# A change to a kernel

A Trainium2 kernel in Tile. Each change is traced through the code before it is run; then its result is given, and at the end why.

## The inputs

From the reference program:

~~~python
D_MODEL = 1024
BATCH = 1
SEQ = 256
DEPTH = 2
GRID_W = 64
CTX_LEN = 256
N_MIXERS = 3
HEAD_DIM = 64
ROPE_BASE = 10000.0
ROPE_PAIRS_PER_AXIS = HEAD_DIM // 4
Q_BLOCK = 128
NORM_EPS = 1e-6
NEG_INF = -1e30
DIFF_HEADS = D_MODEL // (2 * HEAD_DIM)
NA_HEADS = D_MODEL // HEAD_DIM
NA_KH_MAX = 8
NA_KW = 16
SWA_HEADS = D_MODEL // HEAD_DIM
SWA_KV_HEADS = SWA_HEADS // 4
SWA_WINDOW = 128
D_FF = 2816
CONV_W = 3
N_LAYERS_A = (DEPTH + N_MIXERS - 1) // N_MIXERS
N_LAYERS_B = (DEPTH + N_MIXERS - 2) // N_MIXERS
N_LAYERS_C = (DEPTH + N_MIXERS - 3) // N_MIXERS
N_BRANCH = 4
BRANCH_WIDTH = D_MODEL // N_BRANCH
NSA_HEADS = BRANCH_WIDTH // HEAD_DIM
NSA_CMP_LEN = 32
NSA_CMP_STRIDE = 16
NSA_CMP_HIDDEN = 2 * HEAD_DIM
NSA_SEL_LEN = 64
NSA_N_SEL = 16
NSA_WINDOW = 512
NSA_FORCE_BONUS = 1.0e4
POOL_WINDOWS = (2, 4, 8, 16)
POOL_GROUP = BRANCH_WIDTH // len(POOL_WINDOWS)
CONV_WIDTH = 3
FOX_HEADS = BRANCH_WIDTH // HEAD_DIM
ROPE_THETA = 500000.0
ROPE_DIM = HEAD_DIM // 4
def setup_inputs(seed=0):
    out = dict(first_inputs(seed))
    for name, value in second_inputs(seed + 1).items():
        if name != "x":
            out[name + "_2"] = value
    return out
def setup_inputs(seed=0):
    import zlib
    import numpy as np
    out = dict(_drawn_inputs(seed))
    spreads = {}
    factors = {'cmp_pos_2': 4.752, 'cmp_b1_2': 23.454, 'cmp_b2_2': 8.0}
    for name, (base, spread) in spreads.items():
        noise = np.random.default_rng([zlib.crc32(name.encode()), seed]).standard_normal(out[name].shape)
        drawn = base * np.exp(spread * noise) if base else spread * noise
        out[name] = __import__('jax').numpy.asarray(drawn.astype(out[name].dtype))
    for name, factor in factors.items():
        out[name] = (out[name] * factor).astype(out[name].dtype)
    return out
~~~

## The kernel

This version passes the check below. Parts that the changes do not touch are left out, as marked.

~~~python
import math
from contextlib import ExitStack
import numpy as np
import concourse.bass as bass
import concourse.tile as tile
from concourse import mybir
F32 = mybir.dt.float32
F32R = mybir.dt.float32r
AF = mybir.ActivationFunctionType
ALU = mybir.AluOpType
AX = mybir.AxisListType
PS = bass.MemoryType.PSUM
P = 128
D = 1024
KC = 8
T = 256
# ... lines 17 to 25 left out
ADAV = [(0, 5, k) for k in range(KC)] + [(1, v, k) for v in (0, 1, 2, 3, 4, 5) for k in range(KC)]
def _chunks(w, order):
    k, n = w.shape
    v = w.reshape(k // P, P, n // P, P).transpose(2, 1, 0, 3)
    return v[np.asarray(order)]
def _pairs(w, order):
    v = _chunks(w, order)
    n = v.shape[0]
    return v.reshape(n // 2, 2, P, -1).transpose(0, 2, 1, 3).reshape(n // 2, P, -1)
def _cols(v):
    v = np.asarray(v)
    v = v.reshape(v.shape[:-1] + (v.shape[-1] // P, P))
    return np.moveaxis(v, -1, 0)
class Pack:
    def __init__(self):
        self.off, self.parts, self.n = {}, [], 0
    def add(self, name, a):
        a = np.asarray(a, dtype=np.float32)
        a = a.reshape(P, -1)
        self.off[name] = (self.n, self.n + a.shape[1])
        self.parts.append(a)
        self.n += a.shape[1]
# ... lines 48 to 162 left out
def _layout_second(a, i):
    t1, wvs, mg, wb, wo, w1, w2, pw = [], [], [], [], [], [], [], []
    for l in range(DEPTH):
        w = i["w_in_2"][l]
        kc, vc, ks, vs, kw, vw = (w[:, 256 + 64 * j : 320 + 64 * j] for j in range(6))
        q, g, po, cv = w[:, 0:256], w[:, 640:652], w[:, 652:908], w[:, 908:1676]
        fq, fk, fv = w[:, 1676:1932], w[:, 1932:2188], w[:, 2188:2444]
        f, ga, me = w[:, 2444:2448][:, HORD], w[:, 2448:3472], w[:, 3472:]
        g = np.concatenate([g[:, 4 * j : 4 * j + 4][:, HORD] for j in range(3)], axis=1)
        tw = np.concatenate([kc, vc, ks, kw, kw, ks, q, fq, fk, po, cv, ga], axis=1)
        t1.append(_chunks(tw, range(tw.shape[1] // P)).reshape(-1, P, KC * P))
        vv = np.concatenate([vs, vw, fv, g, f], axis=1)
        wvs.append(vv.reshape(2, 4, P, 400).transpose(0, 2, 1, 3).reshape(2, P, 1600))
        mc = _chunks(me, range(32)).reshape(4, 8, P, KC * P)
        mg.append(mc.transpose(1, 2, 0, 3).reshape(8, P, 4, KC * P))
        b = i["w_branch_2"][l].reshape(4, 2, P, 8, P)
        wb.append(b.transpose(3, 2, 0, 1, 4).reshape(8, P, 1024))
        wo.append(_pairs(i["w_out_2"][l], range(8)))
        c1 = i["cmp_w1_2"][l].reshape(2, 32, 64, P)
        w1.append(c1.transpose(0, 2, 1, 3).reshape(P, 2, 2048).transpose(1, 0, 2))
        c2 = i["cmp_w2_2"][l]
        w2.append(np.concatenate([c2[0], c2[0], c2[1]], axis=1))
# ... lines 185 to 188 left out
        pw.append(z.transpose(1, 0, 2).reshape(P, 256))
    a["t1"], a["wvs"], a["mg"], a["wbr"] = np.stack(t1), np.stack(wvs), np.stack(mg), np.stack(wb)
    a["wo2"], a["cw1"] = np.stack(wo), np.stack(w1)
    a["cw2pw"] = np.concatenate([np.stack(w2), np.stack(pw)], axis=2)
class K:
# ... lines 194 to 197 left out
    def nm(self, s):
        self.uid += 1
        return f"{s}_{self.uid}"
    def pool(self, name, bufs=1, space=None):
# ... lines 202 to 204 left out
    def t(self, pool, shape, tag, dt=F32, bufs=None):
        kw = {} if bufs is None else {"bufs": bufs}
        return pool.tile(shape, dt, tag=tag, name=self.nm(tag), **kw)
# ... lines 208 to 212 left out
        self.ps = ctx.enter_context(self.pool("ps", space=PS))
# ... lines 214 to 223 left out
        nc.vector.memset(self.cs, 0.0)
        nc.scalar.activation(self.cs[:, :, 0:2], cc, AF.Silu)
        self.ada = [self.t(self.per, [P, 6, KC, 2], f"ada{l}") for l in range(DEPTH)]
        self.nA = [[self.t(self.per, [P, KC, 2], f"nA{l}{w}") for w in range(2)] for l in range(DEPTH)]
    def C(self, name):
        if name in self.co:
            a, b = self.co[name]
            return self.cst[:, a:b]
        a, b = self.co2[name]
        return self.cst2[:, a:b]
    def V(self, name):
        a, b = self.vo[name]
        return self.vec[:, a:b]
# ... lines 237 to 249 stand in the diff
        ps = self.sb()
        for _ in range(n):
            self.nc.tensor.matmul(ps[:, 0:T], z[:, 0:P], z, start=True, stop=True)
    def split(self, raw, n):
        nc = self.nc
        hi = self.t(self.st, [P, 1024], "whi", F32R, bufs=self.wb)
        lo = self.t(self.st, [P, 1024], "wlo", F32R, bufs=self.wb)
        nc.scalar.activation(hi[:, :n], raw, AF.Copy)
        self.nsplit += 1
        eng = nc.gpsimd if self.pool_every and self.nsplit % self.pool_every == 0 else nc.vector
        eng.tensor_tensor(lo[:, :n], raw, hi[:, :n].bitcast(F32), op=ALU.subtract)
        return hi, lo
    nsplit, pool_every = 0, 0
    wb = 4
    def wload(self, src, units):
# ... lines 265 to 268 left out
        for u in units:
            out.append(self.split(raw[:, o : o + u], u))
            o += u
        return out
    def mm3(self, ps, w, wsl, x, start, stop):
# ... lines 274 to 276 left out
        if self.plan or self.pin:
            self.tc.keep_in_program_order(first)
        nc.tensor.matmul(ps, wh, x[1], start=False, stop=False)
        nc.tensor.matmul(ps, wl, x[0], start=False, stop=stop)
# ... lines 281 to 288 left out
    def step(self):
        self.plan.pop(0)[1]()
# ... lines 291 to 295 left out
    def hilo(self, hi, lo, src, scale=None):
        nc = self.nc
        nc.scalar.activation(hi, src, AF.Copy)
        nc.vector.tensor_tensor(lo, src, hi.bitcast(F32), op=ALU.subtract)
    def ada_load(self, p, raw=None):
        if raw is None:
            raw = self.t(self.st, [P, 2048], "raw", bufs=3)
        self.nc.sync.dma_start(raw, self.i["ada"][p])
        return raw
    def ada_piece(self, p, raw=None):
        self.ada_columns(p, *self.ada_parts(p, raw))
    def ada_parts(self, p, raw=None):
        nc = self.nc
# ... lines 309 to 315 stand in the diff
                    ps[32 * j : 32 * j + 32, 0:256],
                    self.cs[:, 4 * r + j, :],
                    raw[:, 4 * r + j, :],
                    start=(r == 0),
                    stop=(r == 1),
                    tile_position=(0, 32 * j),
                )
# ... lines 323 to 328 stand in the diff
            nc.tensor.transpose(ps[:, 256 + P * v : 256 + P * v + P], part[:, v * P : (v + 1) * P], self.ident)
        (v0, k0), (v1, k1) = PIECES[p]
        ab = self.V("adab").rearrange("p (l v k) -> p l v k", l=DEPTH, v=6)[:, 0, v0 : v1 + 1, k0 : k1 + 1]
        dst = self.ada[0][:, v0 : v1 + 1, k0 : k1 + 1, :].rearrange("p v k c -> p (v k) c") if v0 == v1 else self.ada[0][:, v0 : v1 + 1, k0, :]
        ab = ab.rearrange("p v k -> p (v k)").rearrange("p (a o) -> p a o", o=1)
        col = self.t(self.nrm, [P, 2, 2], "acol", bufs=2)
        nc.vector.tensor_reduce(
            col, ps[:, 256:512].rearrange("p (v j i) -> p v i j", v=2, j=4)[:, :, 0:2, :], axis=AX.X, op=ALU.add
        )
        nc.vector.tensor_tensor(dst, col, ab.to_broadcast([P, 2, 2]), op=ALU.add)
        for v, k in PIECES[p]:
            self.ada_gain(0, v, k)
    def ada_gain(self, l, v, k):
# ... lines 342 to 347 left out
    def ada_steps(self, pool, n, after):
# ... lines 349 to 357 left out
        for _ in range(n):
# ... lines 359 to 373 left out
    def ada_vector(self, g):
        nc = self.nc
        l, v, _ = ADAV[g * KC]
# ... lines 377 to 391 left out
    def norm_add(self, s, x, gain=1.0):
        nc = self.nc
        if s["k"] == 0:
            s["acc"] = self.t(self.nrm, [P, T], "nacc" + s["tag"], bufs=1)
            nc.scalar.activation(s["acc"], x, AF.Square, scale=gain)
        else:
# ... lines 398 to 400 left out
            eng.tensor_tensor(s["acc"], s["acc"], sq, op=ALU.add)
        s["k"] += 1
    def norm_pairs(self, s, x, pool, pin=False):
        nc = self.nc
        for k in range(KC // 2):
            sq = self.t(pool, [P, 512], "p", bufs=4).rearrange("p (e t) -> p e t", e=2)
            first = nc.scalar.activation(sq, x[:, 2 * k : 2 * k + 2, :], AF.Square)
            if pin and k == 0:
                self.tc.keep_in_program_order(first)
# ... lines 410 to 413 left out
    def keep(self, ins):
        if self.ordered:
            self.tc.keep_in_program_order(ins)
    ordered = False
    def norm_mean(self, s):
        nc = self.nc
        ps = self.misc()
        ones = self.C("onesD")
        for t in range(2):
            o = ps[:, 2 * t : 2 * t + 2]
            parts = [s["pair"][:, e, :] for e in range(2)] if "pair" in s else [s["acc"]]
# ... lines 425 to 436 left out
    def norm_bcast(self, rstd):
        nc = self.nc
        ps = self.misc((P, T))
# ... lines 440 to 468 left out
        nc = self.nc
        z = self.t(pool, [P, 2, KC, T + 2], "v", F32R)
        self.fz = z[:, 0], z[:, 1]
        b = self.ada[l][:, 3, :, :]
        nc.scalar.activation(z[:, 0, :, T : T + 2], b, AF.Copy)
        nc.vector.tensor_tensor(z[:, 1, :, T : T + 2], b, z[:, 0, :, T : T + 2].bitcast(F32), op=ALU.subtract)
    def scale_fz(self, l, m):
        nc = self.nc
        x, a = self.xT[:, m, 0:T], self.nA[l][1][:, m, 0:1]
        hi, lo = self.fz[0][:, m, 0:T], self.fz[1][:, m, 0:T]
        nc.scalar.activation(hi, x, AF.Copy, scale=a)
        nc.vector.scalar_tensor_tensor(lo, x, a, hi.bitcast(F32), op0=ALU.mult, op1=ALU.subtract)
    def up_z(self, l, j, accs=None):
# ... lines 482 to 488 stand in the diff
    def up_z_late(self, l, js, late):
# ... lines 490 to 496 stand in the diff
        for ws, pss in res:
            for which in range(2):
                self.proj(pss[which], ws[which], self.fz[0], self.fz[1], T + 2, kcs=range(KC - late, KC))
        return res
    def ffn(self, l, halves, h_hi, h_lo, sts, mid=None, pre=(), bc=None):
        nc, i = self.nc, self.i
        n = T * len(halves)
        cw = self.V("fcw").rearrange("p (l t c) -> p l t c", l=DEPTH, t=3)
        cb = self.V("fcb").rearrange("p (l c) -> p l c", l=DEPTH)
        with self.pool(f"ffn{l}") as fp:
            def up(j, jj, ghi, glo, ws=None, groups=(halves,), pz=None):
                if ws is None:
                    ws = self.wload(i["up"][l, j], [1024, 1024])
                for gr in groups:
                    ns = len(gr)
                    m = T * ns
                    cols = slice(T * gr[0], T * gr[0] + m)
                    us = []
                    for which in range(2):
                        c = which * NF + j
                        if pz:
                            ps = self.t(self.nrm, [P, T], "nt", bufs=5)
                            shift = self.t(self.nrm, [P, 2], "nvar", bufs=2)
                            nc.vector.tensor_copy(shift, pz[which][:, T : T + 2])
# ... lines 521 to 527 stand in the diff
                        pv = ps.rearrange("p (s t) -> p s t", s=ns)
                        uv = u.rearrange("p (s t) -> p s t", s=ns)
                        nc.vector.scalar_tensor_tensor(
                            uv[:, :, 1:T], pv[:, :, 0 : T - 1], cw[:, l, 0, c : c + 1], uv[:, :, 1:T],
                            op0=ALU.mult, op1=ALU.add,
                        )
                        nc.vector.scalar_tensor_tensor(
                            uv[:, :, 0 : T - 1], pv[:, :, 1:T], cw[:, l, 2, c : c + 1], uv[:, :, 0 : T - 1],
                            op0=ALU.mult, op1=ALU.add,
                        )
                        us.append(u)
                    nc.scalar.activation(us[1], us[1], AF.Silu)
                    nc.gpsimd.tensor_tensor(us[0], us[0], us[1], op=ALU.mult)
                    self.hilo(ghi[:, jj, cols], glo[:, jj, cols], us[0])
                return us[0][:, 0:1]
# ... lines 543 to 549 stand in the diff
                    self.mm3(ps, w, slice(o * P, o * P + P), (ghi[:, kc, c], glo[:, kc, c]), kc == 0, kc == NFH - 1)
                for q, h in enumerate(gr):
                    c = slice(T * h, T * h + T)
                    nc.vector.scalar_tensor_tensor(
                        self.xT[:, m, c], ps[:, T * q : T * q + T], self.ada[l][:, 5, m, h : h + 1], self.xT[:, m, c],
                        op0=ALU.mult, op1=ALU.add,
                    )
                    if s == 1:
                        if l == 0:
                            self.norm_add(sts[h], self.xT[:, m, c])
                        else:
                            self.first_res(m)
            for s in range(2):
                ghi = self.t(fp, [P, NFH, n], "ghi", F32R)
                glo = self.t(fp, [P, NFH, n], "glo", F32R)
                first = 0
                if s == 0:
                    first = len(pre)
                    for j, (ws, pz) in enumerate(pre):
                        up(j, j, ghi, glo, ws, [(0,)], pz)
                    if len(halves) == 2:
                        held = [p[0] for p in pre]
                        for j in range(first, 2):
                            held.append(self.wload(i["up"][l, j], [1024, 1024]))
# ... lines 574 to 584 left out
                for m in range(8):
# ... lines 586 to 590 left out
                    if s == 1 and m >= 6 and len(halves) == 2:
                        late.append((ws, m))
# ... lines 593 to 608 left out
    def chain(self, n, l, w, h, st, hh, done=None):
        r = []
        def mean():
            self.ordered = True
            r.append(self.norm_rstd(st))
            self.ordered = False
        def rest():
# ... lines 616 to 620 left out
            if done is not None:
                done.append(bc)
        self.plan = [[n[0], mean], [n[1], rest]]
    def layer0(self):
        nc, i = self.nc, self.i
        with ExitStack() as cx:
# ... lines 627 to 647 left out
            ada_in(2)
            self.warm(14)
            hhi, hlo = self.new_h()
            v = self.t(hp, [P, 4128], "v")[:, 0:4096].rearrange("p (t e) -> p t e", t=4)
            def vacc(vps, kc, w, o, between=None):
                for e, (a, b) in enumerate(((0, 0), (0, 1), (1, 0))):
                    for (tt, hf), ps in vps.items():
                        c = slice(tt * P, tt * P + P)
                        f = slice(o + 512 * hf, o + 512 * hf + 512)
                        nc.tensor.matmul(
                            ps, (hhi, hlo)[a][:, kc, c], w[b][:, f], start=(kc == 0 and e == 0), stop=(kc == KC - 1 and e == 2)
                        )
                    if between and e == 0:
                        between()
# ... lines 662 to 668 stand in the diff
                self.norm_pairs(sts[0], self.xT[:, :, 0:T], hp)
                rstd = self.norm_rstd(sts[0])
                parts = self.ada_parts(0, ada[0])
                bcs[0] = self.norm_bcast(rstd)
                self.ada_columns(0, *parts)
                for kc in range(2):
                    hi = self.t(self.st, [P, 1024], "whi", F32R, bufs=self.wb)
                    lo = self.t(self.st, [P, 1024], "wlo", F32R, bufs=self.wb)
                    ws.append((hi, lo))
                    nc.scalar.activation(hi, avs[kc], AF.Copy)
                    tmp = self.t(self.nrm, [P, T], "nt", bufs=5)
                    A, B = self.nA[0][0][:, kc, 0:1], self.ada[0][:, 0, kc, 0:1]
                    h = hhi[:, kc, 0:T], hlo[:, kc, 0:T]
                    nc.vector.scalar_tensor_tensor(tmp, self.xT[:, kc, 0:T], A, bcs[0], op0=ALU.mult, op1=ALU.mult)
# ... lines 683 to 688 left out
            for kc in range(1, KC):
# ... lines 690 to 693 left out
                if kc > 1:
                    ws.append(self.split(avs[kc], 1024))
# ... lines 696 to 700 left out
                for j in (0, 1) if kc == 1 else (kc,):
# ... lines 702 to 706 left out
                    vacc({k: a for k, a in vps.items() if k[0] >= 2}, j, ws[j], 0)
            vout(vps)
# ... lines 709 to 725 left out
            fill = list(range(KC, len(PIECES)))
            def proj(h):
                ws = self.wload(i["aqk"][h], [1024, 1024])
                res = []
                for which in range(2):
                    ps = self.acc()
                    self.proj(ps, ws[which], hhi, hlo, 512)
                    raw = self.xT[:, which, :]
                    nc.scalar.activation(raw, ps, AF.Copy)
                    self.rope1(hp, raw[:, 0:256], rope)
                    res.append(self.scaled_split(hp, raw, "qk"[which], 512, 0.125 if which == 0 else 1.0))
# ... lines 737 to 739 left out
            vps = {(2, 0): self.sb(), (3, 0): self.sb()}
            for kc in range(KC):
                if kc % 4 == 0:
                    ws = self.wload(i["av1"][kc // 4], [1024, 1024])
                vacc(vps, kc, ws[kc % 4 // 2], 512 * (kc % 2))
            vout(vps, 1)
            def wo(half, m, gr, acc):
                k = T * len(gr)
                ps = acc((P, k))
                w, o = wos[half, m // 4][m % 4 // 2], 512 * (m % 2)
                for e in range(4):
                    c = slice(T * gr[0], T * gr[0] + k)
                    x = (ohi[:, 4 * half + e, c], olo[:, 4 * half + e, c])
                    self.mm3(ps, w, slice(o + e * P, o + e * P + P), x, e == 0, e == 3)
                for q, h in enumerate(gr):
                    c = slice(T * h, T * h + T)
                    nc.vector.scalar_tensor_tensor(
                        self.xT[:, m, c], ps[:, T * q : T * q + T], self.ada[0][:, 2, m, h : h + 1], self.xT[:, m, c],
                        op0=ALU.mult, op1=ALU.add,
                    )
                    if half:
                        self.norm_add(sts[h], self.xT[:, m, c])
                        if h == 0:
                            self.scale_fz(0, m)
# ... lines 764 to 769 stand in the diff
                if h < 7:
                    nxt = proj(h + 1)
                for _ in range((2,2,2,2,1,1,1,1)[h]):
                    self.ada_piece(fill.pop(0))
                if h == 6:
                    for hf in range(2):
                        c = slice(T * hf, T * hf + T)
                        nc.sync.dma_start(self.xT[:, 0:2, c], i["xin"][hf, :, 0:2, :])
                    wo_load(0, 1)
                    for m in (4, 5):
                        wo(0, m, (0, 1), self.acc)
                if h == 7:
                    for m in (6, 7):
                        wo(0, m, (0, 1), self.acc)
                    wo_load(0, 0)
                    for m in (2, 3, 0, 1):
                        wo(0, m, (0, 1), self.acc)
            self.pool_every = 0
            sts = [self.norm_new("xc"[h]) for h in range(2)]
            late = []
            self.new_fz(hp, 0)
            for u in range(2):
# ... lines 792 to 807 stand in the diff
        if self.stop == "l0a":
            return None
        st3 = [self.norm_new("xc"[h]) for h in range(2)]
        self.pool_every = 0
        nxt = []
        def mid(h):
            if not nxt:
                nxt.extend(self.new_h())
            if h == 0:
                self.chain((7, 5), 1, 0, 0, st3[0], nxt)
            else:
                self.chain((6, 3), 1, 0, 1, st3[1], nxt)
        self.ffn(0, (0, 1), hh[0], hh[1], st3, mid, pre, bc)
        self.pool_every = 2
        return nxt
    def proj_v(self, w_in, hhi, hlo, v):
        nc = self.nc
        for hf in range(2):
            ws = {}
            def part(tts):
                vps = {tt: self.acc() if tt < 2 else self.sb() for tt in tts}
                for kc in range(KC):
# ... lines 830 to 833 left out
                    for tt in tts:
                        c = slice(tt * P, tt * P + P)
                        self.mm3r(
                            vps[tt], (hhi[:, kc, c], hlo[:, kc, c]), (w[0][:, o : o + 512], w[1][:, o : o + 512]),
                            kc == 0, kc == KC - 1,
                        )
                for tt in tts:
                    nc.scalar.activation(v[:, tt, hf * 512 : hf * 512 + 512], vps[tt], AF.Copy)
# ... lines 842 to 847 left out
    def proj(self, ps, w, hhi, hlo, n, n0=0, kcs=range(KC)):
# ... lines 849 to 853 left out
    def layer1(self, hh):
        nc, i = self.nc, self.i
        with ExitStack() as cx:
# ... lines 857 to 862 left out
            def qk(h):
                ws = self.wload(i["bqk"][h], [1024, 1024])
                ps = self.acc((P, 256))
                self.proj(ps, ws[0], hhi, hlo, 256)
                q = self.scaled_split(hp, ps, "q", 256, 0.125)
                ps = self.acc()
                self.proj(ps, ws[1], hhi, hlo, 512)
                return q, self.scaled_split(hp, ps, "k", 512, 1.0)
            self.pool_every = 3
            nxt = qk(0)
            for h in range(8):
                q, k = nxt
                self.na_pair(hp, h, q, k, v, ohi, olo)
                if h < 7:
                    nxt = qk(h + 1)
            self.pool_every = 2
            st2 = self.norm_new("x")
            self.new_fz(hp, 1)
            for m2 in range(4):
# ... lines 882 to 888 stand in the diff
                    )
                    self.norm_add(st2, self.xT[:, m, 0:256])
                    self.scale_fz(1, m)
            hhi, hlo = self.new_h()
# ... lines 893 to 899 stand in the diff
            return None
        self.fst = [self.norm_new("x"), self.norm_new("c")]
        self.ffn(1, (0,), hhi, hlo, None, None, pre, bc)
    def na_pair(self, hp, h, q, k, v, ohi, olo):
        nc = self.nc
        bias = self.t(hp, [P, 2, 2, 256], "nab", bufs=2)
        nc.sync.dma_start(bias, self.i["nab"][h].rearrange("p (j b t) -> p j b t", j=2, b=2))
        pT = self.t(hp, [P, 2, 4, 256], "pT", bufs=2)
        for b in range(2):
            sps = self.scores(q, k, slice(b * P, b * P + P), slice(0, 512))
            for j in range(2):
                sp = sps[j]
                nc.vector.tensor_tensor(sp[:, 0:256], sp[:, 0:256], bias[:, j, b, :], op=ALU.add)
                nm = self.t(hp, [P, 4], "nm", bufs=4)
                nc.vector.tensor_reduce(nm[:, 0:1], sp, axis=AX.X, op=ALU.max, negate=True)
                p = self.t(hp, [P, 512], "p", bufs=4)
                nc.scalar.activation(p, sp, AF.Exp, bias=nm[:, 0:1], accum_out=nm[:, 1:2])
                nc.vector.reciprocal(nm[:, 2:3], nm[:, 1:2])
                nc.gpsimd.tensor_scalar(p, p, nm[:, 2:3], 0.0, op0=ALU.mult, op1=ALU.add)
                tp = self.misc()
# ... lines 920 to 922 left out
        o = self.misc((P, 256))
# ... lines 924 to 947 left out
    def mm3r(self, ps, x, w, start, stop):
        nc = self.nc
        first = nc.tensor.matmul(ps, x[0], w[0], start=start, stop=False)
        if self.plan or self.pin:
            self.tc.keep_in_program_order(first)
        nc.tensor.matmul(ps, x[0], w[1], start=False, stop=False)
        nc.tensor.matmul(ps, x[1], w[0], start=False, stop=stop)
        self.tick()
    def scaled_split(self, pool, src, tag, n, scale):
        nc = self.nc
        hi = self.t(pool, [P, n], tag + "hi", F32R, bufs=2)
        lo = self.t(pool, [P, n], tag + "lo", F32R, bufs=2)
        nc.scalar.activation(hi, src, AF.Copy, scale=scale)
        if scale == 1.0:
            nc.vector.tensor_tensor(lo, src, hi.bitcast(F32), op=ALU.subtract)
        else:
            nc.vector.scalar_tensor_tensor(lo, src, scale, hi.bitcast(F32), op0=ALU.mult, op1=ALU.subtract)
        return hi, lo
    def scores(self, q, k, qs, ks):
        sps = [self.sb() for _ in range(2)]
        n = ks.stop - ks.start
# ... lines 969 to 975 stand in the diff
        sw = self.t(pool, [P, 256], "sw", bufs=1)
        nc.vector.stream_shuffle(sw, x, [(j + 16) % 32 for j in range(32)])
        nc.gpsimd.tensor_tensor(sw, sw, tab[:, 1, :], op=ALU.mult)
        nc.vector.tensor_tensor(x, x, tab[:, 0, :], op=ALU.mult)
        nc.vector.tensor_tensor(x, x, sw, op=ALU.add)
    def diff_head(self, hp, h, q, k, v, nlam, ohi, olo):
        nc = self.nc
        o_ps = self.misc((P, 4, P))
        for g in range(2):
            nk = 512 if g == 0 else 256
            kt0 = 0 if g == 0 else 2
            nkt = nk // P
            aT = self.t(hp, [P, nkt, 256], f"aT{g}", bufs=1)
            for b in range(2):
# ... lines 990 to 992 left out
                sps = self.scores(q, k, slice(qt * P, qt * P + P), slice(512 - nk, 512))
                for j in range(2):
                    sp = sps[j]
                    nc.vector.tensor_reduce(nm[:, j : j + 1], sp[:, :nk], axis=AX.X, op=ALU.max, negate=True)
                    p = self.t(hp, [P, 512], "p", bufs=4)
                    nc.scalar.activation(
                        p[:, :nk], sp[:, :nk], AF.Exp, bias=nm[:, j : j + 1], accum_out=nm[:, 2 + j : 3 + j]
                    )
                    ps.append(p)
                nc.vector.reciprocal(nm[:, 4:6], nm[:, 2:4])
                nc.vector.tensor_tensor(nm[:, 5:6], nm[:, 5:6], nlam, op=ALU.mult)
                nc.gpsimd.tensor_scalar(ps[1][:, :nk], ps[1][:, :nk], nm[:, 5:6], 0.0, op0=ALU.mult, op1=ALU.add)
                nc.vector.scalar_tensor_tensor(
                    ps[0][:, :nk], ps[0][:, :nk], nm[:, 4:5], ps[1][:, :nk], op0=ALU.mult, op1=ALU.add
                )
                tp = self.misc()
                for t in range(nkt):
                    nc.tensor.transpose(tp[:, t * P : t * P + P], ps[0][:, t * P : t * P + P], self.ident)
                nc.scalar.activation(
                    aT[:, :, b * P : b * P + P], tp[:, :nk].rearrange("p (k t) -> p k t", k=nkt), AF.Copy
# ... lines 1013 to 1028 left out
        tp = self.misc()
# ... lines 1030 to 1047 left out
    def hybrid(self, l, st, ns_out):
# ... lines 1049 to 1072 left out
        def weights(c):
            if not queue:
                n = 2 if c < 24 else 1
                raw = t(self.st, [P, 2048], "raw", bufs=3)
                nc.sync.dma_start(
                    raw[:, : n * 1024].rearrange("p (c f) -> p c f", c=n),
                    i["t1"][l, c : c + n].rearrange("c p f -> p c f"),
                )
                queue.extend(raw[:, 1024 * e : 1024 * e + 1024] for e in range(n))
            return self.split(queue.pop(0), 1024)
        def chunk(c):
            w = weights(c)
            ps = self.acc((P, T))
            self.proj(ps, w, zhi, zlo, T)
            return ps
        def chunks_late(cs, late):
# ... lines 1089 to 1095 stand in the diff
            return pss
        def rope2(ps, which, tag):
            o = t(hp, [P, T], tag)
            sw = s1()
            nc.vector.stream_shuffle(sw, ps, [j + 8 if j < 8 else j - 8 if j < 16 else j for j in range(32)])
            nc.gpsimd.tensor_tensor(sw, sw, rt[:, 1, :], op=ALU.mult)
            if which == 0:
                nc.vector.scalar_tensor_tensor(o, ps, 0.125, rt[:, 0, :], op0=ALU.mult, op1=ALU.mult)
                nc.vector.scalar_tensor_tensor(o, sw, 0.125, o, op0=ALU.mult, op1=ALU.add)
            else:
                nc.vector.tensor_tensor(o, ps, rt[:, 0, :], op=ALU.mult)
                nc.gpsimd.tensor_tensor(o, o, sw, op=ALU.add)
            return o
        kvT = t(hp, [P, T + 16], "kvT")
        nc.gpsimd.memset(kvT[:, T : T + 16], 0.0)
        pss = chunks_late(range(3), 2)
        nc.vector.tensor_tensor(kvT[:, 0:T], pss[0], bc, op=ALU.mult)
# ... lines 1113 to 1119 stand in the diff
                kc = 4 * u + k
                w = ws[k // 2]
                c = slice(400 * (k % 2), 400 * (k % 2) + 400)
                for tt in range(2):
                    ts_ = slice(tt * P, tt * P + P)
                    self.mm3r(
                        vps[tt][:, 0:400], (zhi[:, kc, ts_], zlo[:, kc, ts_]), (w[0][:, c], w[1][:, c]), kc == 0, kc == KC - 1
                    )
        vs = t(ho, [P, 2, 400], "vs")
        for tt in range(2):
            nc.scalar.activation(vs[:, tt, :], vps[tt][:, 0:400], AF.Copy, scale=rstd[:, tt : tt + 1])
        kcT, vc = self.compress_out(l, hp, self.compress_in(l, hp, kvT), wcp)
        gate = t(hp, [P, 2, 12], "gate")
        nc.scalar.activation(gate, vs[:, :, 384:396], AF.Tanh, scale=0.5)
        nc.vector.tensor_scalar(gate, gate, 0.5, 0.5, op0=ALU.mult, op1=ALU.add)
        pT = {}
        for kind, ty in (("slc", 1), ("win", 2)):
            pT[kind] = t(hp, [P, 2, 4, T], "pT", bufs=2)
            for b in range(2):
                nk = P * (b + 1)
                sp = [self.sb((P, 2, T)) for _ in range(2)]
                for c in range(2):
# ... lines 1142 to 1148 stand in the diff
                    nc.vector.tensor_tensor(d, d, cm, op=ALU.add)
                self.softmax4(hp, sp, nk, b, pT[kind], gate[:, b, 4 * ty : 4 * ty + 4])
        pcT = t(hp, [P, 4, T], "big", bufs=4)[0:16]
        for b in range(2):
            self.cmp_probs(hp, q, kcT, b, gate, pcT)
        o_nsa = []
        for c in range(2):
            o = self.misc((P, T))
            for n, (kind, vcol) in enumerate((("slc", 0), ("win", 64))):
                for kt in range(2):
                    for j in range(2):
                        nc.tensor.matmul(
                            o[64 * j : 64 * j + 64, kt * P : T], vs[:, kt, vcol : vcol + 64],
                            pT[kind][:, kt, 2 * j + c, kt * P : T],
# ... lines 1163 to 1170 left out
            o_nsa.append(oT)
        self.pool_every = 2
        fq, fk = [], []
        for c in range(2):
            o = t(hp, [P, T], f"fq{c}")
            nc.vector.scalar_tensor_tensor(o, chunk(5 + c), 0.125, bc, op0=ALU.mult, op1=ALU.mult)
            fq.append(o)
        for c in range(2):
            o = t(hp, [P, T], f"fk{c}")
            nc.vector.tensor_tensor(o, chunk(7 + c), bc, op=ALU.mult)
            fk.append(o)
        cq, fm0, fm1 = self.forget(l, hp, vs)
        fT = t(hp, [P, 2, 4, T], "pT", bufs=2)
        for b in range(2):
            nk = P * (b + 1)
            fm = (fm0, fm1)[b]
            sp = [self.sb((P, 2, T)) for _ in range(2)]
# ... lines 1188 to 1194 stand in the diff
            self.softmax4(hp, sp, nk, b, fT, None)
        o_fox = []
        for c in range(2):
            o = self.misc((P, T))
            for kt in range(2):
                for j in range(2):
                    vcol = 128 + 64 * (2 * c + j)
                    nc.tensor.matmul(
                        o[64 * j : 64 * j + 64, kt * P : T], vs[:, kt, vcol : vcol + 64], fT[:, kt, 2 * j + c, kt * P : T],
                        start=(kt == 0), stop=(kt == 1), tile_position=(0, 64 * j),
                    )
            oT = t(ho, [P, T], f"ofox{c}")
            nc.scalar.activation(oT, o, AF.Copy)
            o_fox.append(oT)
        pls = []
        icnt = C("icnt").rearrange("p (c t) -> p c t", c=2)
        for c in range(2):
# ... lines 1212 to 1229 left out
            pls.append(pl)
# ... lines 1231 to 1233 left out
        for c in range(2):
            o = s1()
            nc.vector.tensor_tensor(o, chunk(11 + c), bc, op=ALU.mult)
            cxs.append(o)
        for c in range(2):
            o = s1()
            nc.vector.tensor_tensor(o, chunk(13 + c), bc, op=ALU.mult)
            cbs.append(o)
        for c in range(2):
# ... lines 1243 to 1252 left out
            o_conv.append(y)
        o_pool = []
        for c, pl in enumerate(pls):
            ps = self.misc((P, T))
# ... lines 1257 to 1259 left out
            o_pool.append(o)
# ... lines 1261 to 1277 left out
        if l == 0:
            for kc in range(KC):
                x = self.xT[:, kc, 0:T]
                self.tc.keep_in_program_order(
                    nc.gpsimd.tensor_scalar(x, x, V("nout")[:, kc : kc + 1], 0.0, op0=ALU.mult, op1=ALU.add)
                )
                self.tc.keep_in_program_order(nc.gpsimd.tensor_tensor(x, x, b1, op=ALU.mult))
        ha.close()
        self.pool_every = 0
        hp = cx.enter_context(self.pool(f"hb{l}"))
        ahi = t(hp, [P, KC, T], "ahi", F32R)
        alo = t(hp, [P, KC, T], "alo", F32R)
        for n in range(8):
            (wb,) = self.wload(i["wbr"][l, n], [1024])
            wm = []
            for e in range(2):
# ... lines 1294 to 1300 stand in the diff
                nc.scalar.activation(m, m, AF.Tanh, scale=0.5)
                pb = self.misc((P, T))
                for c in range(2):
                    self.mm3(
                        pb, wb, slice((2 * b + c) * P, (2 * b + c) * P + P), (ghi[:, 2 * b + c, :], glo[:, 2 * b + c, :]),
                        c == 0, c == 1,
                    )
                dst = acc if b == 0 else m
                nc.vector.scalar_tensor_tensor(dst, m, 1.0, pb, op0=ALU.add, op1=ALU.mult)
                if b:
                    nc.gpsimd.tensor_tensor(acc, acc, m, op=ALU.add)
            nc.scalar.activation(ahi[:, n, :], acc, AF.Copy, scale=0.5)
            nc.vector.scalar_tensor_tensor(
                alo[:, n, :], acc, 0.5, ahi[:, n, :].bitcast(F32), op0=ALU.mult, op1=ALU.subtract
            )
        if l == 0:
            self.new_z(1)
        for m2 in range(4):
# ... lines 1319 to 1325 stand in the diff
                if l == 0:
                    self.scale_z(1, m)
                self.norm_add(ns_out, x)
                if l == 1 and self.stop != "h1":
                    self.final_chunk(m)
        cx.close()
    def compress_in(self, l, hp, kvT):
        nc, t, V = self.nc, self.t, self.V
        blk = t(hp, [P, 32, 32], "big", bufs=4)
        nc.gpsimd.memset(blk, 0.0)
        pos = V("pos").rearrange("p (l i o) -> p l i o", l=DEPTH, o=1)
        for a in range(2):
            for kv in range(2):
# ... lines 1339 to 1345 left out
        ps = self.misc()
        raws = [t(hp, [P, 2048], "pT", bufs=2) for _ in range(2)]
# ... lines 1348 to 1360 left out
    def compress_out(self, l, hp, part, wcp):
        nc, t, V, C = self.nc, self.t, self.V, self.C
        ps2 = self.misc()
# ... lines 1364 to 1373 left out
        ps3 = self.misc()
# ... lines 1375 to 1391 left out
    def softmax4(self, hp, sp, nk, b, pT, gate):
        nc, t = self.nc, self.t
        nm = t(hp, [P, 16], "nm4", bufs=3)
        for j in range(2):
            nc.vector.tensor_reduce(nm[:, 2 * j : 2 * j + 2], sp[j][:, :, :nk], axis=AX.X, op=ALU.max, negate=True)
        p = t(hp, [P, 4, T], "big", bufs=4)
        for hd in range(4):
            nc.scalar.activation(
                p[:, hd, :nk], sp[hd // 2][:, hd % 2, :nk], AF.Exp, bias=nm[:, hd : hd + 1], accum_out=nm[:, 4 + hd : 5 + hd]
# ... lines 1401 to 1404 left out
        for hd in range(4):
            nc.gpsimd.tensor_scalar(p[:, hd, :nk], p[:, hd, :nk], nm[:, 8 + hd : 9 + hd], 0.0, op0=ALU.mult, op1=ALU.add)
        for kt in range(nk // P):
            tp = self.misc((P, 4, P))
# ... lines 1409 to 1411 left out
    def cmp_probs(self, hp, q, kcT, b, gate, pcT):
        nc, t, C = self.nc, self.t, self.C
        ps = self.sb((P, 2, 2, 16))
# ... lines 1415 to 1432 left out
        tp = self.misc((16, 4, P))
# ... lines 1434 to 1436 left out
    def forget(self, l, hp, vs):
# ... lines 1438 to 1450 left out
        ps = self.misc()
# ... lines 1452 to 1457 left out
        fm0 = t(hp, [P, 4, P], "fm0")
        fm1 = t(hp, [P, 4, T], "big", bufs=4)
        cm = C("causal").rearrange("p (o t) -> p o t", o=1).to_broadcast([P, 4, P])
        for kt in range(2):
            cb = self.misc((P, 4, P))
            for hd in range(4):
                c = cq[:, kt, hd : hd + 1].to_broadcast([P, P])
                nc.tensor.matmul(cb[:, hd, :], c, self.ident, start=True, stop=True)
            if kt == 0:
                nc.vector.tensor_tensor(fm0, cm, cb, op=ALU.subtract)
                nc.vector.tensor_scalar(fm1[:, :, 0:P], cb, -1.0, None, op0=ALU.mult)
            else:
                nc.vector.tensor_tensor(fm1[:, :, P:T], cm, cb, op=ALU.subtract)
        return cq, fm0, fm1
    def final(self, st):
        nc = self.nc
        tiles = [self.misc(), self.misc(), self.sb(), self.sb()]
        for kc in range(KC):
            for tt in range(2):
                nc.tensor.transpose(
                    tiles[2 * (kc // 4) + tt][:, P * (kc % 4) : P * (kc % 4) + P],
                    self.zout[:, kc, tt * P : tt * P + P], self.ident,
                )
        rstd = self.norm_rstd(st)
        with self.pool("outp") as op:
            for n, ps in enumerate(tiles):
                tt, c = n % 2, 512 * (n // 2)
                ob = self.t(op, [P, 512], "ob", bufs=4)
                if tt == 0:
                    nc.scalar.activation(ob, ps, AF.Copy, scale=rstd[:, tt : tt + 1])
                else:
                    nc.vector.tensor_scalar(ob, ps, rstd[:, tt : tt + 1], None, op0=ALU.mult)
                nc.sync.dma_start(self.out[tt * P : tt * P + P, c : c + 512], ob)
# ... lines 1491 to 1496 left out
    def emit_out(self, x0):
        nc = self.nc
        with self.pool("outp") as op:
            for tt in range(2):
                ob = self.t(op, [P, D], "ob", bufs=2)
                for hf in range(2):
                    ps = self.misc()
# ... lines 1504 to 1537 left out
def kernel(**inputs):
# ... lines 1539 to 1544 left out
    ins = {
        k[3:]: nc.dram_tensor(k, v.shape, mybir.dt.from_np(v.dtype), kind="ExternalInput").ap() for k, v in arrays.items()
# ... lines 1547 to 1552 left out
~~~

## The check

Each version is built for the chip and then run in the instruction-level simulator with its race detector on. The run must end, and the outputs must be finite and agree with the reference within bounds. A version can fail by a data race, a semaphore race, a deadlock, NaN or inf, wrong values, a read of memory that it has not written, or a refusal by the build. The simulator fills memory that was never written with NaN and refuses most reads of bytes that still belong to an earlier tile. Tile gives a tile its slot at its first write; tiles of one tag take their slots in the order in which the code first writes them, while other ready work may be reordered; a deadlock over slots is found when the kernel is built. The race detector takes semaphore waits and drains, with what follows from them, as order. Queue order serves between TensorE's matmuls and transposes, except in the row-tile case below; on another engine it does not order a compute instruction's write after an earlier compute instruction's read, whatever the distance. It also counts as data races, when nothing orders them, two engines on one PSUM bank and 32-partition quadrant, reads included; two matmuls from different row tiles of one tiling mode into one bank and quadrant; and two Pool instructions in which different Q7 cores both read or both write the same 16 partitions, the cores being counted from each operand's start partition. A wait on an engine's compute instruction covers its earlier compute instructions. Most reads of SBUF or PSUM bytes last written under another tensor's name are refused, padding included.

## Change 1, to the kernel above

~~~diff
--- before.py
+++ after.py
@@ -237,13 +237,13 @@
     def acc(self, shape=(P, 512)):
         return self.t(self.ps, list(shape), "acc", bufs=2)
     def misc(self, shape=(P, 512)):
-        return self.t(self.ps, list(shape), "misc", bufs=3)
+        return self.t(self.ps, list(shape), "misc", bufs=2)
     def sb(self, shape=(P, 512)):
-        return self.t(self.ps, list(shape), "S", bufs=3)
-    def acc5(self, shape=(P, 512)):
-        self.turn = (self.turn + 1) % 5
-        return self.acc(shape) if self.turn % 2 else self.sb(shape)
-    turn = 0
+        return self.t(self.ps, list(shape), "S", bufs=4)
+    def acc6(self, shape=(P, 512)):
+        self.turn = (self.turn + 1) % 3
+        return self.acc(shape) if self.turn == 1 else self.sb(shape)
+    turn, next_accs = 0, ()
     def warm(self, n):
         z = self.t(self.nrm, [P, T], "nbc", bufs=3)
         self.nc.gpsimd.memset(z, 0.0)
@@ -309,7 +309,7 @@
         if raw is None:
             raw = self.ada_load(p)
         raw = raw.rearrange("p (k c) -> p k c", k=KC)
-        ps = self.misc()
+        ps = (self.sb if self.heads else self.misc)()
         for r in range(2):
             for j in range(4):
                 nc.tensor.matmul(
@@ -323,6 +323,7 @@
         part = self.t(self.nrm, [P, 256], "apart", bufs=2)
         nc.scalar.activation(part, ps[:, 0:256], AF.Copy)
         return ps, part
+    heads = False
     def ada_columns(self, p, ps, part):
         nc = self.nc
         for v in range(2):
@@ -482,7 +483,7 @@
         ws = self.wload(self.i["up"][l, j], [1024, 1024])
         pss = []
         for which in range(2):
-            ps = (accs[which] if accs else self.acc5)((P, T + 2))
+            ps = (accs[which] if accs else self.acc6)((P, T + 2))
             self.proj(ps, ws[which], self.fz[0], self.fz[1], T + 2)
             pss.append(ps)
         return ws, pss
@@ -490,7 +491,7 @@
         res = []
         for j in js:
             ws = self.wload(self.i["up"][l, j], [1024, 1024])
-            pss = [self.acc5((P, T + 2)) for _ in range(2)]
+            pss = [self.acc6((P, T + 2)) for _ in range(2)]
             res.append((ws, pss))
             for which in range(2):
                 self.proj(pss[which], ws[which], self.fz[0], self.fz[1], T + 2, kcs=range(KC - late))
@@ -521,7 +522,7 @@
                             nc.vector.tensor_tensor(ps, pz[which][:, 0:T], bc, op=ALU.mult)
                             nc.scalar.activation(ps, ps, AF.Identity, bias=shift[:, 0:1])
                         else:
-                            ps = self.acc5((P, m))
+                            ps = (self.next_accs.pop() if self.next_accs else self.acc6)((P, m))
                             self.proj(ps, ws[which], h_hi, h_lo, m, T * gr[0])
                         u = self.t(fp, [P, n], f"u{which}", bufs=2)[:, :m]
                         nc.scalar.activation(u, ps, AF.Identity, scale=cw[:, l, 1, c : c + 1], bias=cb[:, l, c : c + 1])
@@ -543,7 +544,7 @@
             def down(ws, m, gr, ghi, glo, s):
                 k = T * len(gr)
                 c0 = T * gr[0]
-                ps = self.acc5((P, k))
+                ps = self.acc6((P, k))
                 for kc in range(NFH):
                     w, o = (ws[0], kc) if kc < 6 else (ws[1], kc - 6)
                     c = slice(c0, c0 + k)
@@ -662,7 +663,7 @@
             def vout(vps, h0=0):
                 for (tt, hf), ps in vps.items():
                     nc.scalar.activation(v[:, tt, (h0 + hf) * 512 : (h0 + hf) * 512 + 512], ps, AF.Copy)
-            vps = {(0, 0): self.acc(), (0, 1): self.acc(), (1, 0): self.sb(), (1, 1): self.sb(), (2, 0): self.sb(), (3, 0): self.misc()}
+            vps = {(0, 0): self.acc(), (0, 1): self.acc(), (1, 0): self.sb(), (1, 1): self.sb(), (2, 0): self.sb(), (3, 0): self.sb()}
             bcs, ws = [None, None], []
             front = {k: a for k, a in vps.items() if k[0] < 2}
             with self.tc.manual_schedule(engines={nc.tensor.engine, nc.scalar.engine, nc.vector.engine}):
@@ -764,6 +765,7 @@
             wos = {}
             def wo_load(half, u):
                 wos[half, u] = self.wload(i["awo"][half, u], [1024, 1024])
+            self.heads = True
             for h in range(8):
                 q, k = nxt
                 self.diff_head(hp, h, q, k, v, nlam, ohi, olo)
@@ -792,16 +794,16 @@
                 wo_load(1, u)
                 for m in range(4 * u, 4 * u + 4):
                     if m < 3:
-                        wo(1, m, (0, 1), self.acc5)
+                        wo(1, m, (0, 1), self.acc6)
                     else:
                         late.append(m)
             hh = self.new_h()
             for m in late:
                 self.pin = True
-                wo(1, m, (0,), self.acc5)
+                wo(1, m, (0,), self.acc6)
             bc = self.normed(0, 1, (0,), sts, hh)
             for m in late:
-                wo(1, m, (1,), self.acc5)
+                wo(1, m, (1,), self.acc6)
             self.chain((8, 16), 0, 1, 1, sts[1], hh)
             pre = [self.up_z(0, 0)]
             self.flush()
@@ -882,7 +884,7 @@
                 ws = self.wload(i["bwo"][m2], [1024, 1024])
                 for e in range(2):
                     m = 2 * m2 + e
-                    ps = self.acc5((P, 256))
+                    ps = self.acc6((P, 256))
                     self.proj(ps, ws[e], ohi, olo, 256)
                     nc.vector.scalar_tensor_tensor(
                         self.xT[:, m, 0:256], ps, self.ada[1][:, 2, m, 0:1], self.xT[:, m, 0:256], op0=ALU.mult, op1=ALU.add
@@ -893,7 +895,8 @@
             done = []
             self.chain((14, 8), 1, 1, 0, st2, (hhi, hlo), done)
             pre = self.up_z_late(1, range(2), 2)
-            pre.append(self.up_z(1, 2, (self.misc, self.misc)))
+            pre.append(self.up_z(1, 2))
+            self.next_accs = [self.misc, self.misc]
             self.flush()
             bc = done[0]
         if self.stop == "l1a":
@@ -969,7 +972,9 @@
         for e, (a, b) in enumerate(((0, 0), (0, 1), (1, 0))):
             for j in range(2):
                 r = slice(64 * j, 64 * j + 64)
-                self.nc.tensor.matmul(sps[j][:, :n], q[a][r, qs], k[b][r, ks], start=(e == 0), stop=(e == 2))
+                mm = self.nc.tensor.matmul(sps[j][:, :n], q[a][r, qs], k[b][r, ks], start=(e == 0), stop=(e == 2))
+                if e or j:
+                    self.tc.keep_in_program_order(mm)
         return sps
     def rope1(self, pool, x, tab):
         nc = self.nc
@@ -1089,7 +1094,7 @@
             ws, pss = [], []
             for c in cs:
                 ws.append(weights(c))
-                pss.append(self.acc5((P, T)))
+                pss.append(self.acc6((P, T)))
                 self.proj(pss[-1], ws[-1], zhi, zlo, T, kcs=range(KC - late))
             for w, ps in zip(ws, pss):
                 self.proj(ps, w, zhi, zlo, T, kcs=range(KC - late, KC))
@@ -1113,7 +1118,7 @@
         kA = rope2(pss[1], 1, "kA")
         kB = rope2(pss[2], 1, "kB")
         q = [rope2(chunk(3 + c), 0, f"q{c}") for c in range(2)]
-        vps = [self.misc() for _ in range(2)]
+        vps = [self.sb() for _ in range(2)]
         for u in range(2):
             ws = self.wload(i["wvs"][l, u], [800, 800])
             for k in range(4):
@@ -1142,7 +1147,11 @@
                     for j in range(2):
                         r = slice(64 * j, 64 * j + 64)
                         kk = kA if (kind == "slc") == (j == 0) else kB
-                        nc.tensor.matmul(sp[j][:, c, :nk], q[c][r, b * P : b * P + P], kk[r, 0:nk], start=True, stop=True)
+                        mm = nc.tensor.matmul(
+                            sp[j][:, c, :nk], q[c][r, b * P : b * P + P], kk[r, 0:nk], start=True, stop=True
+                        )
+                        if c or j:
+                            self.tc.keep_in_program_order(mm)
                 for j in range(2):
                     d = sp[j][:, :, nk - P : nk]
                     cm = C("causal").rearrange("p (o t) -> p o t", o=1).to_broadcast([P, 2, P])
@@ -1188,7 +1197,11 @@
             for c in range(2):
                 for j in range(2):
                     r = slice(64 * j, 64 * j + 64)
-                    nc.tensor.matmul(sp[j][:, c, :nk], fq[c][r, b * P : b * P + P], fk[c][r, 0:nk], start=True, stop=True)
+                    mm = nc.tensor.matmul(
+                        sp[j][:, c, :nk], fq[c][r, b * P : b * P + P], fk[c][r, 0:nk], start=True, stop=True
+                    )
+                    if c or j:
+                        self.tc.keep_in_program_order(mm)
             for hd in range(4):
                 d = sp[hd // 2][:, hd % 2, :nk]
                 nc.vector.scalar_tensor_tensor(d, d, cq[:, b, hd : hd + 1], fm[:, hd, :nk], op0=ALU.add, op1=ALU.add)
@@ -1294,7 +1307,7 @@
                 wm += self.wload(i["mg"][l, n].rearrange("p c f -> p (c f)")[:, 2048 * e : 2048 * e + 2048], [1024, 1024])
             acc = t(hp, [P, T], "macc", bufs=2)
             for b in range(4):
-                ps = self.acc5((P, T))
+                ps = self.acc6((P, T))
                 self.proj(ps, wm[b], zhi, zlo, T)
                 m = t(hp, [P, T], "mm", bufs=2)
                 nc.vector.tensor_tensor(m, ps, bc, op=ALU.mult)
@@ -1319,7 +1332,7 @@
             ws = self.wload(i["wo2"][l, m2], [1024, 1024])
             for e in range(2):
                 m = 2 * m2 + e
-                ps = self.acc5((P, T))
+                ps = self.acc6((P, T))
                 self.proj(ps, ws[e], ahi, alo, T)
                 x = self.xT[:, m, 0:T]
                 nc.vector.tensor_tensor(x, ps, x, op=ALU.add)
~~~

### Trace

1. Hunks in order.
- Pools: `misc` 3 to 2 slots, `S` 3 to 4; `acc5` (acc, S, acc, S, S) becomes `acc6` (turn 1 acc, turns 2 and 0 S); new `next_accs`.
- `ada_parts`: its PSUM tile comes from `S` once `heads` is set.
- `up_z`, `up_z_late`, `down`, `wo`, layer1 `bwo`, `chunks_late`, merge, `wo2`: `acc5` to `acc6`.
- `ffn.up`: pops `next_accs` first, else `acc6`.
- layer0 first `vps`: `(3, 0)` moves from `misc` to `S`.
- `self.heads = True` before the head loop.
- layer1: third `up_z` uses `acc6`; `next_accs = [misc, misc]`.
- `scores`, slc/win scores, fox scores: `keep_in_program_order` on all matmuls but the first.
- hybrid `vps`: `misc` to `S`.

2. PSUM space. The Trainium skill, "PSUM — Partial Sum Buffer", gives 8 banks of 2 KiB per partition. Before: 2+3+3 = 8. After: 2+2+4 = 8. The largest tiles are `[P, 512]`, `[P, 2, T]` and `[P, 4, P]` fp32, each 2048 bytes; `(P, T + 2)` is 1032 bytes. All fit one bank. The memory space of every operand is unchanged, so GpSimd and DMA still see no PSUM tile.

3. Layer0 front. The six accumulators are now 2 acc + 4 S, filling both tags exactly. Does anything else need S while they are open? `warm(14)` takes `self.sb()` earlier; it has only matmul writers and is released before them. In the `manual_schedule` block: `norm_rstd` (its `norm_mean` takes misc A), `ada_parts(0)` takes misc B since `heads` is False, `norm_bcast` takes misc C, `ada_columns` then frees B. C needs A released: A's readers yield `rstd`, which is produced before `norm_bcast(rstd)` in program order. So at most B and C are live: 2 of 2. In the `kc` loop the old code held `(3, 0)` in misc from its first `vacc`, which left 2 slots; now both slots are free for `ada_parts` and the norms. Lines 425-436, 440-468 and most of 690-706 are left out. No shortage shows in the printed lines.

4. Second `vps` (`(2, 0)`, `(3, 0)` in S): 2 of 4, read by `vout(vps, 1)`. Closed.

5. `diff_head` with two misc slots. `o_ps = self.misc((P, 4, P))` is first written, in code order, after the copies into `aT` of g=0 (lines 1013-1028 left out); its matmuls read `aT`. Order of first writes: tp(g0,b0), tp(g0,b1), o_ps, tp(g1,b0), tp(g1,b1), final `tp`. With o_ps live, the tps rotate through one slot. tp(g1,b1) waits for the ScalarE copy `aT[...] <- tp` of b0, which depends only on earlier work. The final `tp = self.misc()` at line 1029 takes that same slot after tp(g1,b1) is copied out. Live maximum is 2. The next head's tp(g0,b0) waits for either slot, both freed by this head's tail.

6. `ada_piece` inside the head loop takes S. Its matmuls, the copy into `part`, the transposes into `ps[:, 256:512]` and the `tensor_reduce` all follow within `ada_piece`, so the tile is short-lived. `scores` takes two S tiles per block, released after the `Exp`. Every byte read (`0:256`, then `256:512`) is written under the new tile first, as the write lines are untouched. `heads` stays True afterwards; `fill` is drained in the loop (2+2+2+2+1+1+1+1 = 12 pops), and no printed line calls `ada_parts` later.

7. Long-lived `pre` in layer1. `up_z_late(1, range(2), 2)` opens four `acc6` tiles, `up_z(1, 2)` two more, all held until `ffn` reads `pz`. Six consecutive `acc6` calls cover two full cycles of `turn` from any start: turns 1,2,0,1,2,0 give 2 acc and 4 S. That fills both tags exactly. Does another `acc6` call fall between them and shift the pattern? The `chain` steps fire from `tick`: `mean` runs `norm_rstd` (misc), `rest` produces `bc`, through `norm_bcast` (misc) by the printed names; lines 616-620 are left out. These need misc only, and both misc slots are now free, where the old code gave two of three to `up_z(1, 2)`. The `bwo` tiles before are released by the VectorE `scalar_tensor_tensor` into `xT`, issued earlier. Release of `pz` needs `bc`, which needs no acc or S slot, so no cycle forms.

8. `next_accs` in `ffn(1)`. `flush()` precedes; the three `pre` trips take the `if pz:` path and pop nothing. `len(halves) == 1`. The first plain `up` (j=3) pops misc for which=0 and which=1; the list is then empty and `acc6` resumes. Both tiles are read by `activation(u, ps, ...)` and the two `scalar_tensor_tensor`. Their `first_mm` start comes from `proj`, unchanged. In layer0 `next_accs` is `()`, falsy, so `.pop()` is never reached on the tuple.

9. Layer0 `pre`: `[self.up_z(0, 0)]` holds two `acc6` tiles: (acc, S), (S, acc) or (S, S). At most 1 acc and 2 S are held, leaving at least 1 acc and 2 S for the `up` calls. `chunks_late(range(3), 2)` holds three consecutive: 1 acc + 2 S. Both fit.

10. Hybrid `vps` in S: written after the `pss` tiles are consumed; even with the two of those that are in S unreleased, 2+2 = 4 slots. Read by `activation(vs..., vps[tt][:, 0:400])` over the 400 written columns. Among the other misc users: `compress_in`'s `ps` hands over `part`; `compress_out` has `ps2`, `ps3`; `forget` has `ps`, then `cb` twice, each read at once; `final` holds 2 misc tiles while `norm_rstd(st)` needs a third.

11. `final` followed through. `tiles = [self.misc(), self.misc(), self.sb(), self.sb()]`. kc=0: tt=0 writes tiles[0], tt=1 writes tiles[1]; both misc slots are taken. kc=4..7 write tiles[2], tiles[3] in S. Then `rstd = self.norm_rstd(st)`; the printed norm path is `norm_mean` with `ps = self.misc()`, a third misc tile, written by matmul after the transposes in code order. Tiles of one tag are first written in code order, so it cannot take a slot ahead of tiles[0] and tiles[1]. tiles[0] is released only after `activation(ob, ps, AF.Copy, scale=rstd[:, tt : tt + 1])`, tiles[1] only after `tensor_scalar(ob, ps, rstd[...])`. Both need `rstd`, and `rstd` needs the third slot. With 3 slots this fitted exactly; with 2 it is a cycle. The diff leaves `final` untouched. The body of `norm_rstd` and the call of `final` are left out; `final_chunk` and `ns_out` accumulation point to this path, and no `rstd` can sum over partitions without a PSUM tile.

12. The added `keep_in_program_order` calls. They tie each score matmul but the first of its group to the TensorE instruction before it. j=0 and j=1 are different row tiles but write different tiles, hence different banks. Two fresh S slots are available per block, so these edges close no cycle. Reuse of a bank by the other row tile passes through the release, which waits for the ScalarE or VectorE readers.

13. Weighing. Space, operands and the six-tile `pre` set close by count. The one fault that follows from printed lines is step 11: two misc slots held by transposed output tiles whose readers need `rstd`, whose matmul needs a third misc slot. It holds on every schedule and is found at build, before any race or value could show. The forecast is a slot deadlock in `final`.

Verdict before the run: it deadlocks (chance of passing: 10 in 100).

### Result

The version deadlocked.

~~~text
DeadlockException: Deadlock detected!
Tile misc_2746_16476 (needed by I-16477, InstMatmult from kernel.py::427) is waiting for a slot of tag 'misc' of pool 'ps' (bufs=2); all of that tag's slots are held by misc_2742_16456, misc_2743_16457.
If the tiles on a line above must be live at the same time, raise bufs= for their tag or give some of them another tag.
  line 1562, in kernel: with tile.TileContext(nc, schedule_with_timeline_sim=True) as tc:
~~~

## Trying a fix

Step 11 found this. By the printed code, `misc_2742_16456` and `misc_2743_16457` match `tiles[0]` and `tiles[1]` of `final`; `misc_2746_16476`, needed by I-16477 at line 427, is the tile of `norm_mean`. Two slots (`bufs=2`) cannot hold three tiles, so the output tiles must leave `misc`.

~~~diff
--- before.py
+++ after.py
@@ -1485,5 +1485,5 @@
     def final(self, st):
         nc = self.nc
-        tiles = [self.misc(), self.misc(), self.sb(), self.sb()]
+        tiles = [self.acc(), self.sb(), self.sb(), self.sb()]
         for kc in range(KC):
             for tt in range(2):
~~~

The four output tiles hold 1 of 2 `acc` and 3 of 4 `S` slots, so the norm has both `misc` slots and the cycle is gone. Earlier `acc6` tiles of the `wo2` loop come first in code order and are freed by VectorE without `rstd`. PSUM stays at 8 banks. The remaining risk is a second fault, a slot shortage or a race, that the build's stop hid. Chance of passing: 85 in 100.

The patched version passed the check.

The run confirms that the norm finishes once the output tiles leave `misc`, and that no second fault stops the check; the patched version was not run on a chip. The words "the output tiles must leave `misc`" are too strict: moving one of the two would leave a slot for the norm, which had only one left beside them before the change. Placing line 427 in `norm_mean` rests on a left-out line. The patch removes the cycle itself and adds no explicit ordering; the output tiles now wait for earlier tiles of `acc` and `S` instead of `misc`. It gives up one `acc` and one more `S` slot during `final`; the change's slot counts stay. No other printed place needs the same mend.

## Why change 1 failed

The deciding rule comes from the check's description: a tile takes its slot at its first write, and the tiles of one tag are first written in code order. A slot comes free only after its tile's last use. Before the change, the third `misc` slot let the norm's tile exist beside the two output tiles that wait for `rstd`; the lines of `final` were the same.

On a chip. The build stops while the instructions are being ordered, so no program exists and nothing reaches a chip.

The trace in hindsight. Step 11 decided it, by the right cause. One clause of it is too wide: a sum over partitions does not need a PSUM tile in general, since the Trainium skill, "GPSIMD Engine Reference", gives cross-partition reduction directly in SBUF to GpSimd. This kernel's norm does use a matmul, so the conclusion stands. Step 11 took the link from `norm_rstd` to `norm_mean` on a left-out body; the message, a matmul waiting on `misc` behind two consecutively numbered holders, supports it.

Steps 3, 5, 6, 7, 9 and 10 rested partly on left-out lines: among them the norm bodies, the tail of `diff_head`, the `chain` steps, `compress_in` and `compress_out`. The patched version differs from the failing one only in `final`, so the other slot requests of the change, including 2 `acc` plus 4 `S` for layer1's `pre`, can be met at build. The pass does not test each of those hunks alone.

To carry over. When a change lowers `bufs` of a tag, in PSUM or in SBUF, count the peak of live tiles at every user of that tag, including functions the diff leaves untouched. Look for tiles whose readers need a value that is itself computed through a new tile of the same tag.
